# A change to a kernel

A Trainium2 kernel in Tile. Each change is traced through the code before it is run; then its result is given, and at the end why.

## The inputs

From the reference program:

~~~python
D_MODEL = 1024
BATCH = 1
SEQ = 512
DEPTH = 1
CHUNK = 64
D_MIX = D_MODEL
GROUP_W = D_MIX // 4
EPS = 1e-6
SB_HEADS = 4
SB_HEAD_DIM = GROUP_W // SB_HEADS
SB_BLOCK = 128
RG_WIDTH = GROUP_W
RG_BLOCKS = 4
RG_BLOCK_DIM = RG_WIDTH // RG_BLOCKS
RG_CONV = 4
RG_C = 8.0
HG_HEADS = 4
HG_DK = GROUP_W // HG_HEADS
HG_DV = GROUP_W // HG_HEADS
M2_HEADS = 4
M2_HEAD_DIM = GROUP_W // M2_HEADS
M2_GROUPS = 2
M2_STATE = 128
M2_CONV = 4
M2_CONV_DIM = GROUP_W + 2 * M2_GROUPS * M2_STATE
N_EXPERTS = 32
TOP_K = 4
D_FF = D_MODEL
SWIGLU_LIMIT = 7.0
SWIGLU_ALPHA = 1.702
MOE_BLOCK = 128
IN_WIDTHS = ([GROUP_W] * 3
             + [GROUP_W] * 2
             + [GROUP_W] * 4
             + [GROUP_W, M2_CONV_DIM, M2_HEADS])
D_IN = sum(IN_WIDTHS)
kernel_name = "hybrid_sb_rglru_hgrn2_ssd_moe"
_first_inputs = setup_inputs
_narrow_inputs = setup_inputs
~~~

The reference program's inputs, by name, type and shape:

~~~text
x: float32 [1, 512, 1024]
norm_mix_g: float32 [1, 1024]
w_in: float32 [1, 1024, 3332]
sb_norm_g: float32 [1, 256]
rg_conv_w: float32 [1, 4, 256]
rg_conv_b: float32 [1, 256]
rg_wa: float32 [1, 4, 64, 64]
rg_ba: float32 [1, 256]
rg_wx: float32 [1, 4, 64, 64]
rg_bx: float32 [1, 256]
rg_lambda: float32 [1, 256]
rg_norm_g: float32 [1, 256]
hg_lower_bounds: float32 [1, 256]
hg_norm_g: float32 [1, 256]
m2_conv_w: float32 [1, 4, 768]
m2_conv_b: float32 [1, 768]
m2_dt_bias: float32 [1, 4]
m2_a_log: float32 [1, 4]
m2_d: float32 [1, 4]
m2_norm_g: float32 [1, 256]
w_out: float32 [1, 1024, 1024]
norm_ffn_g: float32 [1, 1024]
router_w: float32 [1, 1024, 32]
router_b: float32 [1, 32]
moe_w_gu: float32 [1, 32, 1024, 2048]
moe_b_gu: float32 [1, 32, 2048]
moe_w_down: float32 [1, 32, 1024, 1024]
moe_b_down: float32 [1, 32, 1024]
final_norm_g: float32 [1024]
~~~

## The kernel

This version passes the check below. Parts that the changes do not touch are left out, as marked.

~~~python
import concourse.bass as bass
import concourse.tile as tile
from concourse import mybir
from concourse.bass import ds
from concourse.masks import make_identity
from concourse._compat import with_exitstack
from contextlib import ExitStack
from itertools import islice
import concourse._compat as _compat
def _quiet(msg, *args, **kwargs):
    pass
_compat.warn_once_per_call_stack = _quiet
# ... lines 13 to 17 left out
FR = mybir.dt.float32r
BF = mybir.dt.bfloat16
I32 = mybir.dt.int32
U32 = mybir.dt.uint32
AF = mybir.ActivationFunctionType
OP = mybir.AluOpType
PSUM = bass.MemoryType.PSUM
# ... lines 25 to 31 stand in the diff
       ("m2_conv_b", 6), ("m2_norm_g", 2), ("norm_ffn_g", 8)]
NE, NHV = 32, 13
LIMIT, ALPHA = 7.0, 1.702
RING = 8
NTB = 64
BIG, LL = 7, (0, 8, 15)
GA = [4] + [3] * 6 + [2] + [3] * 8
def moe_consts(tc, a, keep, ra, ident, gcol, bgu, bd):
# ... lines 40 to 58 left out
    nc.vector.tensor_tensor(pc[:, 4:5], pc[:, 4:5], pc[:, 3:4], op=OP.subtract)
    krow = c["krow"] = keep.tile([128, 32], F32, name="krow")
    nc.vector.tensor_scalar(krow, iota[:, 0:32], 0.0, -131072.0, op0=OP.is_equal, op1=OP.mult)
    nc.vector.tensor_tensor(krow, krow, iota[:, 0:32], op=OP.subtract)
# ... lines 63 to 69 left out
    nc.gpsimd.affine_select(tris, of, pattern=[[1, 128]], compare_op=OP.is_gt, fill=0.0, base=0, channel_multiplier=-1)
# ... lines 71 to 83 left out
def moe_biases(tc, a, bp, st):
# ... lines 85 to 87 left out
    bd = bp.tile([96, D], FR, tag="yS", name="bd")
# ... lines 89 to 95 left out
    for f in range(2):
# ... lines 97 to 99 left out
        g.tensor_tensor(b, b, bgu[:, cols], op=OP.subtract)
# ... lines 101 to 121 left out
class Router:
# ... lines 123 to 154 left out
    def bank(r):
        return r.mp.tile([128, 512], F32, name="m")
    def rstd_a(r, o, i_, scale):
        r.nc.scalar.activation(o, i_, AF.Ln, bias=r.eps, scale=scale)
        r.nc.scalar.activation(o, o, AF.Exp, scale=-0.5)
    def rstd_b(r, o, i_, scale, tmp):
        nc = r.nc
        nc.vector.tensor_scalar(i_, i_, scale, EPS, op0=OP.mult, op1=OP.add)
# ... lines 163 to 184 left out
        nc.scalar.activation(xh, h, AF.Square, accum_out=r.ssq[:, i:i + 1])
# ... lines 186 to 238 left out
    def tables(r):
# ... lines 240 to 251 left out
        sc = r.sc = rt.tile([96, 8], F32, name="sc")
# ... lines 253 to 258 left out
        PM = r.PM = rt.tile([96, NTB], F32, name="PM")
# ... lines 260 to 272 left out
    def more(r):
        nc, c, rt = r.nc, r.c, r.tb
        pc, iota, pk, PM, sc = c["pc"], c["iota"], r.pk, r.PM, r.sc
# ... lines 276 to 350 left out
def moe(ctx, tc, a, out, acc, c, ring, first, rt, mp, hp, s2p, bp, sp):
# ... lines 352 to 354 left out
    def bank():
# ... lines 356 to 358 left out
        def __init__(u, col, heavy, base=0):
# ... lines 360 to 411 left out
    def bias(us):
# ... lines 413 to 431 left out
    def gemm1(us, chunk, pre, k):
        W = chunk(k)
# ... lines 434 to 487 left out
    def gemm2(us, chunk, pre, f):
        W = down_tile(chunk, f)
        for u in us:
# ... lines 491 to 495 left out
            elif u.base:
                if f == 1:
                    act_t(u, 0, None)
                if f % 2:
                    for j in range(2):
                        W = down_tile(chunk, f - 1 + j)
# ... lines 502 to 528 left out
    def combine(u):
# ... lines 530 to 532 left out
        sc = pc[:, 0:1] if u.heavy else pc[:, 2:3] if u.base else pc[:, 1:2]
        nc.vector.tensor_scalar(S, p, sc, None, op0=OP.is_equal)
# ... lines 535 to 618 left out
    def loader(n):
        got = dict(enumerate(first)) if n == 0 else {}
        reg = None
        if n:
            col = seq[n][0].col
# ... lines 624 to 692 left out
    def final(after=None):
# ... lines 694 to 697 left out
        ws = []
        for j in range(0, NT, 2):
            for i in (j, j + 1):
                if after is not None:
                    after(i)
                o = wk.tile([128, D], F32, tag="av", name="fsq")
                nc.scalar.activation(o, acc[:, i, :], AF.Square, accum_out=fs[:, i:i + 1])
            v, ri, t_ = (fs[:, 4 * x + j:4 * x + j + 2] for x in range(3))
            rt.rstd_a(ri, v, 1.0 / D)
            ws.append((j, v, ri, t_))
        for j, v, ri, t_ in ws:
# ... lines 709 to 744 left out
def tile_kernel(ctx, tc, a, out):
    nc = tc.nc
    idp = ctx.enter_context(tc.tile_pool(name="idp", bufs=1))
    mp = ctx.enter_context(tc.tile_pool(name="mp", bufs=4, space=PSUM))
    mix_es = ctx.enter_context(ExitStack())
    ra_es = ctx.enter_context(ExitStack())
    mixtp = mix_es.enter_context(tc.tile_pool(name="mixtp", bufs=1))
    br_es = mix_es.enter_context(ExitStack())
    const = br_es.enter_context(tc.tile_pool(name="const", bufs=1))
    ps_es = mix_es.enter_context(ExitStack())
    ps = ps_es.enter_context(tc.tile_pool(name="ps", bufs=4, space=PSUM))
    proj_es = mix_es.enter_context(ExitStack())
    pre = ExitStack()
    prep = pre.enter_context(tc.tile_pool(name="prep", bufs=1))
    uw = proj_es.enter_context(tc.tile_pool(name="uw", bufs=1, side="right"))
    wst = proj_es.enter_context(tc.tile_pool(name="wst", bufs=3, side="right"))
    ctx.enter_context(tc.manual_schedule())
    def pbank():
        return ps.tile([128, 512], F32, name="p")
    def mbank():
        return mp.tile([128, 512], F32, name="m")
    xin = prep.tile([128, NT, D], F32, name="xin")
    for i in range(NT):
# ... lines 768 to 774 stand in the diff
            c0 = blocks[len(loaded)]
            w = wst.tile([128, KD, 260], F32, name="wnat")
            nc.sync.dma_start(w[:, :, 0:256], a["w_in"][0, :, c0:c0 + 256].rearrange("(k p) c -> p k c", p=128))
            if c0 == 512:
                nc.sync.dma_start(w[:, :, 256:260], a["w_in"][0, :, 3328:3332].rearrange("(k p) c -> p k c", p=128))
# ... lines 780 to 799 left out
        for hh in range(2):
            h = 2 * ti + hh
            nc.sync.dma_start(dcol[64 * hh:64 * hh + 64, ti:ti + 1], a["m2_d"][0:1, h:h + 1].to_broadcast([64, 1]))
    wab = const.tile([128, 4, 128], F32, name="wab")
# ... lines 804 to 807 left out
    tiny_t = const.tile([128, 1], F32, name="tiny_t")
    nc.gpsimd.memset(tiny_t, 2.0 ** -62)
    nc.gpsimd.memset(wab, 0.0)
    for ti in range(2):
        for hh in range(2):
            r = slice(64 * hh, 64 * hh + 64)
            nc.sync.dma_start(wab[r, ti, r], a["rg_wa"][0, 2 * ti + hh])
            nc.sync.dma_start(wab[r, 2 + ti, r], a["rg_wx"][0, 2 * ti + hh])
    uH = uw.tile([128, KD, T], FR, name="uH")
    uL = uw.tile([128, KD, T], FR, name="uL")
# ... lines 818 to 820 left out
    nc.scalar.preload_act_table_set("natural_log_exp_and_others")
    pk = [mbank() if k < 4 else pbank() for k in range(KD - 1)]
# ... lines 823 to 825 left out
    for i in range(NT):
        scr = prep.tile([128, D], F32, name="scr", bufs=2)
        ri = rst[:, i:i + 1]
        nc.scalar.activation(scr, xin[:, i, :], AF.Square, accum_out=ssq[:, i:i + 1])
        nc.scalar.activation(ri, ssq[:, i:i + 1], AF.Ln, bias=eps_t, scale=1.0 / D)
        nc.scalar.activation(ri, ri, AF.Exp, scale=-0.5)
        xs.append(prep.tile([128, D], F32, name="xs", bufs=4))
# ... lines 833 to 835 left out
    pg = pbank()
    nc.tensor.transpose(pg[:, :KD], prow0, ident[:KD, :KD])
    nc.vector.tensor_copy(gmix, pg[:, :KD])
    def split_w(w):
        m, n = w.shape[1:]
        wh = wst.tile([128, 1040], FR, name="wh")[:, :m * n].rearrange("p (m n) -> p m n", m=m)
        wl = wst.tile([128, 1040], FR, name="wl")[:, :m * n].rearrange("p (m n) -> p m n", m=m)
        nc.scalar.activation(wh, w, AF.Copy)
        nc.vector.tensor_tensor(wl, w, wh.bitcast(F32), op=OP.subtract)
# ... lines 845 to 847 left out
    class Item:
# ... lines 849 to 865 left out
        def mm(s, half):
            if half == 0 or s.tok is not None:
                s.p = mbank()
            for k in (range(KD) if s.tok is not None else range(4 * half, 4 * half + 4)):
                for q in range(3):
                    u_ = uL if q == 1 else uH
                    if s.tok is None:
                        nc.tensor.matmul(s.p, s.ws[q // 2][:, k, :], u_[:, k, :], start=(k == 0 and q == 0),
                                         stop=(k == KD - 1 and q == 2))
                    else:
                        i = s.tok
                        nc.tensor.matmul(s.p[:, :s.n], u_[:, k, 128 * i:128 * i + 128], s.ws[k // 4][q // 2][:, k % 4, :],
                                         start=(k == 0 and q == 0), stop=(k == KD - 1 and q == 2))
    def split_ahead():
        def room(m):
            held = sum(items[x].parts() for x in range(st_["i"], m))
            for x in range(st_["i"]):
                if items[x].tok is not None and items[x].block == items[st_["i"]].block:
                    return 3 - held - (2 if items[x].j == 0 else 0)
            return 3 - held
        while st_["split"] < min(len(items), st_["i"] + 3) and items[st_["split"]].parts() <= room(st_["split"]):
            items[st_["split"]].split()
            st_["split"] += 1
    def steps():
        while st_["i"] < len(items):
            n = st_["i"]
            s = items[n]
            s.mm(0)
# ... lines 894 to 897 left out
            if s.tok is None:
                s.mm(1)
# ... lines 900 to 903 left out
    def fill(n=1):
        for _ in range(n):
            next(filler, None)
    raw = {}
    def to_raw(name, sl, scale=None):
        def f(s):
            if name not in raw:
                raw[name] = t4(name)
            if scale is None:
                nc.scalar.activation(raw[name][:, sl, :], s.p, AF.Copy)
            else:
                nc.scalar.activation(raw[name][:, sl, :], s.p, AF.Copy, scale=scale)
        return f
    def conv_to(name, sl, xp, wname, nti, bname, j):
        def f(s):
            if name not in raw:
                raw[name] = t4(name)
            dst = raw[name][:, sl, :]
            x_ = xpads[xp][:, 0:T + 3]
            nc.scalar.activation(x_[:, 3:], s.p, AF.Copy)
            nc.scalar.activation(dst, s.p, AF.Identity, bias=col(bname, j), scale=col(wname, 3 * nti + j))
            for k in range(3):
                nc.vector.scalar_tensor_tensor(dst, x_[:, k:k + T], col(wname, k * nti + j), dst, op0=OP.mult, op1=OP.add)
        return f
    def v_dt(s):
        if "va" not in raw:
            raw["va"] = t4("va")
        nc.scalar.activation(raw["va"].rearrange("p i (b c) -> p (i b) c", b=2)[:, s.tok, :], s.p[:, 0:256], AF.Copy)
        nc.vector.tensor_tensor(dtr[:, s.tok, :], s.p[:, 256:260], dtb[:, 0, :], op=OP.add)
    def v_i(s):
        if "vi" not in raw:
            raw["vi"] = t4("vi")
        nc.scalar.activation(raw["vi"].rearrange("p i (b c) -> p (i b) c", b=2)[:, s.tok, :], s.p[:, 0:256], AF.Copy)
    def add(block, *evacs):
        for j, e in enumerate(evacs):
# ... lines 939 to 952 stand in the diff
        if k == 1:
            pk.append(pbank())
            for i in range(NT):
                xT(pk[7], i, 7)
        g = gmix[:, k:k + 1]
        nc.scalar.activation(uH[:, k, :], pk[k], AF.Copy, scale=g)
        nc.vector.scalar_tensor_tensor(uL[:, k, :], pk[k], g, uH[:, k, :].bitcast(F32), op0=OP.mult, op1=OP.subtract)
# ... lines 960 to 968 left out
    nc.gpsimd.affine_select(tri, ones, pattern=[[1, 128]], compare_op=OP.is_ge, fill=0.0, base=0,
                            channel_multiplier=-1)
    restart = const.tile([128, T], F32, name="restart")
    nc.gpsimd.memset(restart, 1.0)
    nc.gpsimd.memset(restart.rearrange("p (c j) -> p c j", j=128)[:, :, 0:1], 0.0)
# ... lines 974 to 979 left out
    def masks():
        nc.vector.tensor_tensor(xx, ii, jj, op=OP.bitwise_xor)
        for lv in (0, 1, 2, 3, 4):
            sh = prep.tile([128, 128], I32, name="sh", bufs=2)
# ... lines 984 to 989 left out
    mixp = br_es.enter_context(tc.tile_pool(name="mixp", bufs=1))
    def t4(name):
        return mixp.tile([128, 2, T], F32, tag="t4", bufs=T4, name=name)
    def t2(name):
        return mixp.tile([128, T], F32, tag="t2", bufs=4, name=name)
    dtr = mixp.tile([128, NT, 4], F32, name="dtr")
    xpads = [mixp.tile([128, T + 4], F32, name=f"xpad{i}") for i in range(2)]
    for xp in xpads:
        nc.gpsimd.memset(xp[:, 0:3], 0.0)
    fill(4)
    pps = pbank()
# ... lines 1001 to 1005 left out
    def col(name, j):
        return par[:, pcol[name] + j:pcol[name] + j + 1]
    AO = (0, 512, None, 896)
    fill(8)
    qT, kT = raw["qT"], raw["kT"]
    units = [(i, hp) for i in range(NT) for hp in range(2)]
    A = [dict(i=i, hp=hp, W=128 * (i + 1)) for i, hp in units]
    aT = []
    def a_z(u):
        i, hp, W = u["i"], u["hp"], u["W"]
        u["p"] = []
        for hh in range(2):
            b = 64 * hh
            p = pbank()
            nc.tensor.matmul(p[:, :W], qT[b:b + 64, hp, 128 * i:128 * i + 128], kT[b:b + 64, hp, :W], start=True, stop=True)
            u["p"].append(p)
    def a_evac(u):
        i, W = u["i"], u["W"]
        u["z"] = z = t4("z")
        for hh in range(2):
            nc.scalar.activation(z[:, hh, :W], u["p"][hh][:, :W], AF.Copy)
        nc.gpsimd.affine_select(z[:, :, 128 * i:W], z[:, :, 128 * i:W], pattern=[[0, 2], [-1, 128]],
                                compare_op=OP.is_gt, fill=-1e5, base=0, channel_multiplier=1)
    def a_keep(u):
        W = u["W"]
        zz = u["z"][:, :, :W]
        u["el"], u["cc"] = t4("el"), t4("cc")
        ee = u["el"][:, :, :W]
        nc.vector.scalar_tensor_tensor(ee, zz, -1.0, zz, op0=OP.mult, op1=OP.min)
        nc.scalar.activation(ee, ee, AF.Exp)
        nc.scalar.activation(ee, ee, AF.Ln, bias=1.0)
        nc.vector.tensor_scalar(u["cc"][:, :, :W], zz, 0.0, None, op0=OP.max)
    def a_scan(u):
        for hh in range(2):
            r_ = lambda t_: t_[:, hh, :u["W"]][:, ::-1]
            nc.vector.tensor_tensor_scan(r_(u["cc"]), r_(u["cc"]), r_(u["el"]), 0.0, op0=OP.add, op1=OP.add)
    def a_exp(u):
        zz = u["z"][:, :, :u["W"]]
        nc.vector.tensor_tensor(zz, zz, u["cc"][:, :, :u["W"]], op=OP.subtract)
        nc.scalar.activation(zz, zz, AF.Exp)
    def ablk(h, j, lo, n):
        return aT[4][:, 256 * h + lo:256 * h + lo + n] if j == 2 else aT[h][:, AO[j] + lo:AO[j] + lo + n]
    def a_tr(u):
        if not aT:
            aT.extend(t4(f"aT{h}").rearrange("p a b -> p (a b)") for h in range(5))
        i = u["i"]
        for hh in range(2):
            p = pbank()
            for j in range(i + 1):
                nc.tensor.transpose(p[:, 128 * j:128 * j + 128], u["z"][:, hh, 128 * j:128 * j + 128], ident)
            for j in range(i + 1):
                o = ablk(2 * u["hp"] + hh, j, 128 * (i - j), 128)
                if hh:
                    nc.vector.tensor_copy(o, p[:, 128 * j:128 * j + 128])
                else:
                    nc.scalar.activation(o, p[:, 128 * j:128 * j + 128], AF.Copy)
    def side(g, n=1):
# ... lines 1063 to 1070 stand in the diff
            sqs.append(t2("sq"))
            nc.scalar.activation(sqs[-1], o, AF.Square)
        yield
        for j, o in enumerate(os):
            if not (mats == "all" and j):
                p = bank()
                if mats == "all":
                    for q, sq in enumerate(sqs):
                        nc.tensor.matmul(p, ones, sq, start=q == 0, stop=q == len(sqs) - 1)
                else:
                    nc.tensor.matmul(p, mats, sqs[j], start=True, stop=True)
                yield
                rr = t2("rr")
                nc.scalar.activation(rr, p, AF.Ln, bias=eps_t, scale=1.0 / cnt)
                nc.scalar.activation(rr, rr, AF.Exp, scale=-0.5)
            m = t2("mm")
# ... lines 1087 to 1094 stand in the diff
    lbx = par[:, c0:c0 + 2]
    nc.vector.tensor_tensor(lb[:, 0, :], lbx, lbx, op=OP.subtract)
    nc.scalar.activation(lb[:, 0, :], lb[:, 0, :], AF.Exp)
    nc.vector.reciprocal(lb[:, 1, :], lb[:, 0, :])
    nc.vector.tensor_tensor(lb[:, 0, :], lb[:, 0, :], lb[:, 1, :], op=OP.mult)
    nc.vector.tensor_tensor(lb[:, 0, :], lb[:, 0, :], lb[:, 0, :], op=OP.subtract)
    nc.vector.tensor_scalar(lb[:, 1, :], lb[:, 0, :], -1.0, 1.0, op0=OP.mult, op1=OP.add)
# ... lines 1102 to 1104 left out
    def d_small():
        dv = dtr.rearrange("p i h -> p (i h)")
        nc.vector.scalar_tensor_tensor(de, dv, -1.0, dv, op0=OP.mult, op1=OP.min)
        nc.scalar.activation(de, de, AF.Exp)
        nA = dtb[:, 2, :]
        nc.scalar.activation(nA, dtb[:, 1, :], AF.Exp)
        yield
        nc.vector.tensor_scalar(dw_, de, 1.0, None, op0=OP.add)
        nc.scalar.activation(dl, dw_, AF.Ln)
        nc.vector.tensor_scalar(ddw, dw_, -1.0, None, op0=OP.add)
        nc.vector.tensor_scalar(dz0, ddw, 0.0, None, op0=OP.is_equal)
        nc.vector.tensor_tensor(ddw, ddw, dz0, op=OP.add)
        nc.vector.reciprocal(ddw, ddw)
        yield
        nc.vector.tensor_tensor(dl, dl, dz0, op=OP.add)
        nc.vector.tensor_tensor(dl, dl, ddw, op=OP.mult)
        nc.vector.tensor_tensor(dl, dl, de, op=OP.mult)
        nc.vector.scalar_tensor_tensor(dt, dv, 0.0, dl, op0=OP.max, op1=OP.add)
        nc.vector.scalar_tensor_tensor(da.rearrange("p (i h) -> p i h", h=4), dt.rearrange("p (i h) -> p i h", h=4), -1.0,
                                       nA[:, None, :].to_broadcast([128, NT, 4]), op0=OP.mult, op1=OP.mult)
        yield
        p = mbank()
        nc.tensor.matmul(p[:, 0:16], tri, da, start=True, stop=True)
        nc.tensor.matmul(p[:, 16:32], ones, da, start=True, stop=True)
        yield
        nc.vector.tensor_copy(cs, p[:, 0:16])
        nc.vector.tensor_copy(tot, p[:, 16:32])
        nc.vector.tensor_tensor(rem, tot, cs, op=OP.subtract)
        nc.vector.tensor_tensor(rem2[:, 0:12], rem[:, 0:12], tot[:, 4:16], op=OP.add)
        nc.vector.tensor_tensor(rem3[:, 0:8], rem2[:, 0:8], tot[:, 8:16], op=OP.add)
        yield
        p = mbank()
        nc.tensor.transpose(p[:16, 0:128], cs, ident)
        yield
        nc.vector.tensor_copy(csT, p[:16, 0:128])
        yield
    def rg_const():
        lam = raw["lam"] = mixp.tile([128, 3, 2], F32, name="lam")
        c = pcol["rg_lambda"]
        lx = par[:, c:c + 2]
        nc.vector.scalar_tensor_tensor(lam[:, 0, :], lx, -1.0, lx, op0=OP.mult, op1=OP.min)
        nc.scalar.activation(lam[:, 0, :], lam[:, 0, :], AF.Exp)
        w, dw, z0 = (mixp.tile([128, 2], F32, name=f"lw{i}") for i in range(3))
        l = lam[:, 1, :]
        nc.vector.tensor_scalar(w, lam[:, 0, :], 1.0, None, op0=OP.add)
        nc.scalar.activation(l, w, AF.Ln)
        yield
        nc.vector.tensor_scalar(dw, w, -1.0, None, op0=OP.add)
        nc.vector.tensor_scalar(z0, dw, 0.0, None, op0=OP.is_equal)
        nc.vector.tensor_tensor(l, l, z0, op=OP.add)
        nc.vector.tensor_tensor(dw, dw, z0, op=OP.add)
        nc.vector.reciprocal(dw, dw)
        nc.vector.tensor_tensor(l, l, dw, op=OP.mult)
        nc.vector.tensor_tensor(l, l, lam[:, 0, :], op=OP.mult)
        nc.vector.tensor_scalar(w, lx, 0.0, -1.0, op0=OP.min, op1=OP.mult)
        nc.vector.tensor_tensor(l, l, w, op=OP.add)
# ... lines 1161 to 1261 stand in the diff
            dd = t4("dd")
            G_ = bl(cG)
            nc.vector.tensor_tensor(bl(dd), G_, G_[:, :, m - 1:m].to_broadcast([128, T // m, 2 * m]), op=OP.subtract)
            nc.scalar.activation(ex.rearrange("p i (b j) -> p (i b) j", j=m), bl(dd)[:, :, m:], AF.Exp)
            nc.scalar.activation(ey.rearrange("p i (b j) -> p (i b) j", j=m), bl(dd)[:, :, :m], AF.Exp, scale=-1.0)
        return ex, ey
    def c_qk(lv, ex, ey):
        if lv == 0:
            ev = lambda t_: t_.rearrange("p i (b two) -> p i b two", two=2)
            nc.gpsimd.tensor_copy(ev(Q)[:, :, :, 0], ev(cq)[:, :, :, 0])
            nc.gpsimd.tensor_copy(ev(K)[:, :, :, 0], ev(ck)[:, :, :, 0])
            nc.vector.tensor_tensor(ev(Q)[:, :, :, 1], ev(cq)[:, :, :, 1], ex, op=OP.mult)
            nc.vector.tensor_tensor(ev(K)[:, :, :, 1], ev(ck)[:, :, :, 1], ey, op=OP.mult)
        else:
            m = 1 << lv
# ... lines 1277 to 1282 stand in the diff
            for hh in range(2):
                p = pbank()
                pv = p.rearrange("p (x t) -> p x t", t=128)
                b = 64 * hh
                for c2 in range(2):
                    for ti in range(2):
                        t0 = 128 * (2 * cp + c2)
                        nc.tensor.matmul(pv[:, 2 * c2 + ti, :], K[b:b + 64, ti, t0:t0 + 128], Q[b:b + 64, ti, t0:t0 + 128],
                                         start=True, stop=True)
                out_.append((sc[hh][:, cp], pv))
        return out_
    def c_post(lv, out_):
        for dst, pv in out_:
# ... lines 1296 to 1299 left out
            elif lv == 5:
                nc.scalar.activation(dst[0:32, :, 32:64], pv[0:32, :, 32:64], AF.Copy)
                nc.scalar.activation(dst[64:96, :, 96:128], pv[64:96, :, 96:128], AF.Copy)
            else:
                nc.scalar.activation(dst[0:64, :, 64:128], pv[0:64, :, 64:128], AF.Copy)
    LT = []
    LO = lambda h, j, lo, n: LT[4][:, 256 * h + lo:256 * h + lo + n] if j == 2 else LT[h][:, AO[j] + lo:AO[j] + lo + n]
    def d_decay(h):
        pr = mbank()
# ... lines 1309 to 1312 left out
        for j in range(NT):
            nc.vector.tensor_scalar(LO(h, j, 0, 128), pr[:, 128 * j:128 * j + 128], cs[:, 4 * j + h:4 * j + h + 1], 0.0,
                                    op0=OP.subtract, op1=OP.min)
        for j in range(NT):
            for i in range(j + 1, NT):
                bias = (rem, rem2, rem3)[i - j - 1]
                nc.scalar.activation(LO(h, j, 128 * (i - j), 128), pr[:, 128 * i:128 * i + 128], AF.Exp,
                                     bias=bias[:, 4 * j + h:4 * j + h + 1])
        for j in range(NT):
            nc.scalar.activation(LO(h, j, 0, 128), LO(h, j, 0, 128), AF.Exp)
            nc.gpsimd.affine_select(LO(h, j, 0, 128), LO(h, j, 0, 128), pattern=[[1, 128]], compare_op=OP.is_ge,
                                    fill=0.0, base=0, channel_multiplier=-1)
        yield
    def decays():
# ... lines 1327 to 1335 stand in the diff
    b4 = lambda t_: t_.rearrange("p i (c j) -> p (i c) j", j=128)
    for lv in range(7):
        o_ = c_mm(lv)
        if lv < 6:
            c_qk(lv + 1, *exy)
        c_post(lv, o_)
        if lv < 5:
# ... lines 1343 to 1349 stand in the diff
            ring = ctx.enter_context(tc.tile_pool(name="ring", bufs=RING, side="right"))
            s2p = ctx.enter_context(tc.tile_pool(name="s2p", bufs=6, side="right"))
            won = []
            for k in range(0, KD, 2):
                w = ring.tile([128, 2048], F32, name="wch")
                nc.sync.dma_start(w.rearrange("p (j f) -> p j f", j=2),
                                  a["w_out"][0, 128 * k:128 * k + 256, :].rearrange("(j p) f -> p j f", p=128))
                won += [w[:, 0:1024], w[:, 1024:2048]]
            for _ in range(3):
                w = ring.tile([128, 2048], F32, name="wch")
                LT.extend((w[:, 0:1024], w[:, 1024:2048]))
# ... lines 1361 to 1366 stand in the diff
            nc.vector.tensor_tensor(b4(dl_), b4(cG)[:, :, 127:128].to_broadcast([128, 8, 128]), b4(cG), op=OP.subtract)
            nc.scalar.activation(dl_, dl_, AF.Exp)
            side(sL, 4)
        if lv == 5:
            nc.vector.tensor_copy(gl, eG.rearrange("p i (c j) -> p i c j", j=128)[:, :, :, 127])
            nc.vector.tensor_tensor(dl_, dl_, ck, op=OP.mult)
            nc.vector.tensor_tensor(eG, eG, cq, op=OP.mult)
            qh = eG
            side(sL, 4)
        fill(1)
    def wo_half(n, c2, keep):
        if keep is not None:
            if c2 == 0:
                keep.append(ring.tile([128, 2048], FR, tag="wch", name="wos"))
            woH, woL = (keep[-1][:, 1024 * c2 + 512 * x:1024 * c2 + 512 * x + 512] for x in range(2))
        else:
            woH = s2p.tile([128, 512], FR, tag="s2", name="woH")
            woL = s2p.tile([128, 512], FR, tag="s2", name="woL")
        w = won[n][:, 512 * c2:512 * c2 + 512]
        nc.scalar.activation(woH, w, AF.Copy)
# ... lines 1387 to 1400 stand in the diff
                yield
            while m <= n - (lag(n) if lag else 0) or n == N - 1 and m < N:
                wo_mm(ps_[1][todo[m][1]], i0 + 1, todo[m][0], todo[m][1], *ws[m])
                m += 1
                if n == N - 1 and lag is not None:
# ... lines 1406 to 1424 stand in the diff
    def d_score(g, j):
        n = T - 128 * j
        p = mbank()
        nc.tensor.matmul(p[:, :n], xc[2 + g][:, 128 * j:128 * j + 128], xc[4 + g][:, 128 * j:], start=True, stop=True)
        return p
    def d_loop():
        pscore = d_score(0, 0)
        for i2 in range(2):
            p = mbank()
            for i in range(2):
                for ti in range(2):
                    nc.tensor.transpose(p[:, 256 * i + 128 * ti:256 * i + 128 * ti + 128],
                                        xc[ti][:, 128 * (2 * i2 + i):128 * (2 * i2 + i) + 128], ident)
# ... lines 1438 to 1441 left out
        for x, (g, j) in enumerate(gj):
            n = T - 128 * j
            if j == 0:
                po = mbank()
# ... lines 1446 to 1454 left out
            if j == NT - 1:
                if g == 0:
                    raw["y"] = t4("y")
                y = raw["y"][:, g, :]
                nc.vector.scalar_tensor_tensor(y, xc[g], dcol[:, g:g + 1], po, op0=OP.mult, op1=OP.add)
                nc.vector.tensor_tensor(y, y, zg[:, g, :], op=OP.mult)
# ... lines 1461 to 1463 left out
    oC = [pbank(), pbank()]
    for c in range(NT):
        t0 = 128 * c
        if c < NT - 1:
            pt = pbank()
# ... lines 1469 to 1471 left out
            nc.scalar.activation(kn, pt[:, 0:256], AF.Copy)
        for ti in range(2):
            for hh in range(2):
                h = 2 * ti + hh
                o = oC[ti][64 * hh:64 * hh + 64, t0:t0 + 128]
                nc.tensor.matmul(o, vi[:, c, 64 * h:64 * h + 64], sc[hh][:, c // 2, 2 * (c % 2) + ti, :],
                                 start=True, stop=c == 0)
            if c:
                for hh in range(2):
# ... lines 1481 to 1487 stand in the diff
            for ti in range(2):
                for hh in range(2):
                    h = 2 * ti + hh
                    nc.tensor.matmul(pu[64 * hh:64 * hh + 64, 64 * ti:64 * ti + 64], kn[:, 64 * h:64 * h + 64],
                                     vi[:, c, 64 * h:64 * h + 64], start=True, stop=True)
            for ti in range(2):
                if c == 0:
                    nc.vector.tensor_copy(st[:, ti, :], pu[:, 64 * ti:64 * ti + 64])
                else:
# ... lines 1497 to 1513 stand in the diff
    ps_es.close()
    br_es.close()
    hp = ctx.enter_context(tc.tile_pool(name="hp", bufs=2, space=PSUM))
    accp = ctx.enter_context(tc.tile_pool(name="accp", bufs=1, side="right"))
    tb = ctx.enter_context(tc.tile_pool(name="tb", bufs=1, side="right"))
    ra = ra_es.enter_context(tc.tile_pool(name="ra", bufs=1, side="right"))
# ... lines 1520 to 1522 left out
    side(th0, 100)
# ... lines 1524 to 1529 left out
    hh_ = [hp.tile([128, 1024], F32, name="h") for _ in range(2)]
    pb = [[h_[:, 0:512], h_[:, 512:1024]] for h_ in hh_]
    th1 = wo_steps(pb, 2, lambda n: min(LAG, 3 + 2 * ((n + 2) // 4)))
    side(th1, 2)
    residual(pa[0], 0)
    residual(pa[1], 1)
    t0, t1 = rt.tile(0), rt.tile(1)
    g0 = rt.gather0()
    for n in range(14):
        side(th1)
        if n % 2:
            side(t0)
            if n > 1:
                side(t1)
    side(t0, 100)
    side(t1, 100)
    residual(pb[0], 2)
    t2_, t3_ = rt.tile(2), None
    for x in ORD:
        if x == "w":
            side(th1)
        elif x == "a":
            side(t2_)
        elif x == "g":
            side(g0)
        elif x == "r":
            side(th1, 100)
            mix_es.close()
            sp = ctx.enter_context(tc.tile_pool(name="sp", bufs=3))
            while len(first) < RING - 1:
                first.append(moe_chunk(nc, ring, a, None, len(first)))
            h3 = hp.tile([128, 1024], F32, name="h")
            t3_ = rt.tile(3, [h3[:, 0:512], h3[:, 512:1024]])
            residual(pb[1], 3)
        else:
            side(t3_)
    while len(first) < RING:
        first.append(moe_chunk(nc, ring, a, None, len(first)))
    ra_es.close()
    moe(tc, a, out, acc, mc, ring, first, rt, mp, hp, s2p, bp, sp)
_INS = ["x", "norm_mix_g", "w_in", "sb_norm_g", "rg_conv_w", "rg_conv_b", "rg_wa", "rg_ba", "rg_wx", "rg_bx",
        "rg_lambda", "rg_norm_g", "hg_lower_bounds", "hg_norm_g", "m2_conv_w", "m2_conv_b", "m2_dt_bias", "m2_a_log",
        "m2_d", "m2_norm_g", "w_out", "norm_ffn_g", "router_w", "router_b", "moe_w_gu", "moe_b_gu", "moe_w_down",
        "moe_b_down", "final_norm_g"]
def kernel(**inputs):
    import numpy as _np
    import concourse.bacc as _bacc
    from concourse.bass_utils import run_bass_kernel_spmd as _run
# ... lines 1578 to 1588 left out
~~~

## The check

Each version is built for the chip and then run in the instruction-level simulator with its race detector on. The run must end, and the outputs must be finite and agree with the reference within bounds. A version can fail by a data race, a semaphore race, a deadlock, NaN or inf, wrong values, a read of memory that it has not written, or a refusal by the build. The simulator fills memory that was never written with NaN and refuses most reads of bytes that still belong to an earlier tile. Tile gives a tile its slot at its first write; tiles of one tag take their slots in the order in which the code first writes them, while other ready work may be reordered; a deadlock over slots is found when the kernel is built.

## Change 1, to the kernel above

~~~diff
--- before.py
+++ after.py
@@ -25,7 +25,8 @@
 T, D, KD, NT = 512, 1024, 8, 4
 EPS = 1e-6
 T4 = 17
-LAG = 8
+LAG = 5
+AH0, AH1 = 2, 2
 ORD = 'wawgwgwawgawgwarbabbabggbbgg'
 PAR = [("sb_norm_g", 2), ("rg_conv_w", 8), ("rg_conv_b", 2), ("rg_ba", 2), ("rg_bx", 2),
        ("rg_lambda", 2), ("rg_norm_g", 2), ("hg_lower_bounds", 2), ("hg_norm_g", 2), ("m2_conv_w", 24),
@@ -768,7 +769,7 @@
         nc.sync.dma_start(xin[:, i, :], a["x"][0, 128 * i:128 * (i + 1), :])
     prow0 = prep.tile([KD, 128], F32, name="prow0")
     nc.sync.dma_start(prow0, a["norm_mix_g"].rearrange("o (r p) -> (o r) p", p=128))
-    blocks = [0, 256, 512, 1536, 1280, 1792, 2048, 768, 1024, 2304, 2560, 2816, 3072]
+    blocks = [0, 256, 1536, 1280, 512, 768, 1024, 2304, 2048, 1792, 2560, 2816, 3072]
     loaded = []
     def load_block():
         if len(loaded) < len(blocks):
@@ -939,14 +940,14 @@
             items.append(Item(block, j, e, j if len(evacs) == 4 else None))
     add(0, to_raw("qT", 0, 0.125), to_raw("qT", 1, 0.125))
     add(1, to_raw("kT", 0), to_raw("kT", 1))
-    add(2, v_dt, v_dt, v_dt, v_dt)
-    add(3, to_raw("cf", 0), to_raw("cf", 1))
-    add(4, to_raw("cq", 0), to_raw("cq", 1))
-    add(5, v_i, v_i, v_i, v_i)
-    add(6, to_raw("cg", 0), to_raw("cg", 1))
-    add(7, *(conv_to("bx", j, j, "rg_conv_w", 2, "rg_conv_b", j) for j in range(2)))
-    add(8, to_raw("bg", 0), to_raw("bg", 1))
-    add(9, to_raw("zg", 0), to_raw("zg", 1))
+    add(2, to_raw("cf", 0), to_raw("cf", 1))
+    add(3, to_raw("cq", 0), to_raw("cq", 1))
+    add(4, v_dt, v_dt, v_dt, v_dt)
+    add(5, *(conv_to("bx", j, j, "rg_conv_w", 2, "rg_conv_b", j) for j in range(2)))
+    add(6, to_raw("bg", 0), to_raw("bg", 1))
+    add(7, to_raw("zg", 0), to_raw("zg", 1))
+    add(8, to_raw("cg", 0), to_raw("cg", 1))
+    add(9, v_i, v_i, v_i, v_i)
     for x in range(3):
         add(10 + x, *(conv_to(f"xc{x}", j, j, "m2_conv_w", 6, "m2_conv_b", 2 * x + j) for j in range(2)))
     for k in range(KD):
@@ -1063,8 +1064,11 @@
         for _ in range(n):
             if next(g, "end") == "end":
                 return
-    mH = mixtp.tile([128, KD, T], FR, name="mH")
-    mL = mixtp.tile([128, KD, T], FR, name="mL")
+    mHL = [[mixtp.tile([128, 4, T], FR, name=f"m{x}") for x in "HL"], None]
+    def m_(x, k):
+        return mHL[k // 4][x][:, k % 4, :]
+    def bt(name):
+        return mixtp.tile([128, 4, T], F32, tag="mcd", bufs=2, name=name)
     def norm_out(os, mats, cnt, gname, k0, gates=None, bank=mbank):
         sqs = []
         for o in os:
@@ -1087,8 +1091,8 @@
             nc.vector.scalar_tensor_tensor(m, o, col(gname, j), rr, op0=OP.mult, op1=OP.mult)
             if gates is not None:
                 nc.vector.tensor_tensor(m, m, gates[j], op=OP.mult)
-            nc.scalar.activation(mH[:, k0 + j, :], m, AF.Copy)
-            nc.vector.tensor_tensor(mL[:, k0 + j, :], m, mH[:, k0 + j, :].bitcast(F32), op=OP.subtract)
+            nc.scalar.activation(m_(0, k0 + j), m, AF.Copy)
+            nc.vector.tensor_tensor(m_(1, k0 + j), m, m_(0, k0 + j).bitcast(F32), op=OP.subtract)
             yield
     lb = const.tile([128, 2, 2], F32, name="lb")
     c0 = pcol["hg_lower_bounds"]
@@ -1161,101 +1165,13 @@
         nc.vector.tensor_scalar(lam[:, 2, :], l, 8.0, None, op0=OP.mult)
         nc.vector.tensor_scalar(lam[:, 1, :], lam[:, 2, :], -1.0, None, op0=OP.mult)
         yield
-    sD, rc = d_small(), rg_const()
-    a_z(A[0])
-    a_evac(A[0])
-    for n in range(8):
-        u = A[n]
-        if n < 7:
-            a_z(A[n + 1])
-        a_keep(u)
-        fill(2)
-        a_scan(u)
-        if n < 7:
-            a_evac(A[n + 1])
-        a_exp(u)
-        fill(1)
-        if n:
-            a_tr(A[n - 1])
-        side(sD)
-        side(rc)
-    cf, cq = raw["cf"], raw["cq"]
-    nc.scalar.activation(cf, cf, AF.Sigmoid)
-    sg = t4("sg")
-    nc.scalar.activation(sg, cq, AF.Sigmoid)
-    fill(1)
-    a_tr(A[7])
-    for j in range(2):
-        nc.vector.tensor_scalar(cf[:, j, :], cf[:, j, :], lb[:, 1, j:j + 1], lb[:, 0, j:j + 1], op0=OP.mult, op1=OP.add)
-    ck, cG = t4("ck"), t4("cG")
-    nc.gpsimd.tensor_scalar(ck, cf, -1.0, 1.0, op0=OP.mult, op1=OP.add)
-    nc.vector.tensor_tensor(cq, cq, sg, op=OP.mult)
-    fill(1)
-    nc.scalar.preload_act_table_set("natural_log_exp_and_others")
-    for j in range(2):
-        nc.scalar.activation(cf[:, j, :], cf[:, j, :], AF.Ln, bias=tiny_t)
-        nc.vector.tensor_tensor_scan(cG[:, j, :], restart, cf[:, j, :], 0.0, op0=OP.mult, op1=OP.add)
-    va = raw["va"].rearrange("p i (b c) -> p (i b) c", b=2)
-    oA = t4("oA")
-    for hp in range(2):
-        p = pbank()
-        for j in range(NT):
-            for hh in range(2):
-                h = 2 * hp + hh
-                nc.tensor.matmul(p[64 * hh:64 * hh + 64, 128 * j:], va[:, j, 64 * h:64 * h + 64],
-                                 ablk(h, j, 0, T - 128 * j), start=j == 0, stop=j == NT - 1)
-        nc.scalar.activation(oA[:, hp, :], p, AF.Copy)
-    nA = norm_out([oA[:, 0, :], oA[:, 1, :]], "all", 256, "sb_norm_g", 0)
-    cg = raw["cg"]
-    vi = raw["vi"].rearrange("p i (b c) -> p (i b) c", b=2)
-    def b_all():
-        bx, bg, lam = raw["bx"], raw["bg"], raw["lam"]
-        t1 = t4("t1")
-        nc.scalar.activation(t1, bg, AF.Square)
-        nc.vector.tensor_scalar(t1, t1, 0.044715, 1.0, op0=OP.mult, op1=OP.add)
-        nc.vector.tensor_tensor(t1, t1, bg, op=OP.mult)
-        yield
-        brr, big, bth = t4("brr"), t4("big"), t4("bth")
-        for j in range(2):
-            for x, (o, bn) in enumerate(((brr, "rg_ba"), (big, "rg_bx"))):
-                p = mbank()
-                nc.tensor.matmul(p, wab[:, 2 * x + j, :], bx[:, j, :], start=True, stop=True)
-                nc.scalar.activation(o[:, j, :], p, AF.Sigmoid, bias=col(bn, j))
-        yield
-        for j in range(2):
-            nc.scalar.activation(bth[:, j, :], brr[:, j, :], AF.Tanh, scale=lam[:, 2, j:j + 1])
-        nc.scalar.activation(t1, t1, AF.Sigmoid, scale=1.5957691216057308)
-        nc.vector.tensor_tensor(big, big, bx, op=OP.mult)
-        nc.vector.tensor_tensor(bg, bg, t1, op=OP.mult)
-        yield
-        for j in range(2):
-            nc.scalar.activation(brr[:, j, :], brr[:, j, :], AF.Exp, scale=lam[:, 1, j:j + 1])
-        mu = t4("mu")
-        nc.vector.tensor_tensor(mu, brr, brr, op=OP.mult)
-        nc.vector.scalar_tensor_tensor(bth, mu, 1.0, bth, op0=OP.add, op1=OP.mult)
-        yield
-        nc.scalar.activation(bth, bth, AF.Sqrt)
-        nc.scalar.preload_act_table_set("natural_log_exp_and_others")
-        yield
-        nc.vector.memset(bth[:, :, 0:1], 1.0)
-        nc.vector.tensor_tensor(big, big, bth, op=OP.mult)
-        for j in range(2):
-            nc.vector.tensor_tensor_scan(bth[:, j, :], brr[:, j, :], big[:, j, :], 0.0, op0=OP.mult, op1=OP.add)
-        yield
-        nc.vector.tensor_tensor(bth, bth, bg, op=OP.mult)
-        raw["hs"] = bth
-        yield
-    sc = [t4(f"sc{hh}").rearrange("p a (x t) -> p a x t", t=128) for hh in range(2)]
-    Q, K = t4("qb"), t4("kb")
-    for tt_ in (Q, K):
-        nc.gpsimd.memset(tt_, 0.0)
     def c_dec(lv):
         ex = t2("ex").rearrange("p (i b) -> p i b", i=2)
         ey = t2("ey").rearrange("p (i b) -> p i b", i=2)
         if lv == 0:
             ev = lambda t_: t_.rearrange("p i (b two) -> p i b two", two=2)
-            nc.scalar.activation(ex, ev(cf)[:, :, :, 1], AF.Exp)
-            nc.scalar.activation(ey, ev(cf)[:, :, :, 1], AF.Exp, scale=-1.0)
+            nc.scalar.activation(ex, ev(cG)[:, :, :, 1], AF.Exp)
+            nc.scalar.activation(ey, ev(cG)[:, :, :, 1], AF.Exp, scale=-1.0)
         else:
             m = 1 << lv
             bl = lambda t_: t_.rearrange("p i (b j) -> p (i b) j", j=2 * m)
@@ -1277,6 +1193,99 @@
             bl = lambda t_: t_.rearrange("p i (b j) -> p (i b) j", j=2 * m)
             nc.vector.tensor_tensor(bl(Q)[:, :, m:], bl(cq)[:, :, m:], ex.rearrange("p i (b j) -> p (i b) j", j=m), op=OP.mult)
             nc.vector.tensor_tensor(bl(K)[:, :, :m], bl(ck)[:, :, :m], ey.rearrange("p i (b j) -> p (i b) j", j=m), op=OP.mult)
+    sD, rc = d_small(), rg_const()
+    a_z(A[0])
+    a_evac(A[0])
+    for n in range(8):
+        u = A[n]
+        if n < 7:
+            a_z(A[n + 1])
+        a_keep(u)
+        fill(2)
+        a_scan(u)
+        if n < 7:
+            a_evac(A[n + 1])
+        a_exp(u)
+        fill(1)
+        if n:
+            a_tr(A[n - 1])
+        if n > 2:
+            side(sD, 1 + (n > 5))
+        side(rc)
+        if n == 2:
+            cf, cq = raw["cf"], raw["cq"]
+            nc.scalar.activation(cf, cf, AF.Sigmoid)
+            nc.scalar.activation(cq, cq, AF.Silu)
+            nc.scalar.preload_act_table_set("natural_log_exp_and_others")
+            fill(2)
+            cG = t4("cG")
+            for j in range(2):
+                nc.vector.tensor_scalar(cf[:, j, :], cf[:, j, :], lb[:, 1, j:j + 1], lb[:, 0, j:j + 1], op0=OP.mult, op1=OP.add)
+        if n == 3:
+            nc.scalar.activation(cG, cf, AF.Ln, bias=tiny_t)
+            nc.gpsimd.tensor_scalar(cf, cf, -1.0, 1.0, op0=OP.mult, op1=OP.add)
+        if n == 4:
+            exy = c_dec(0)
+        if n == 5:
+            for j in range(2):
+                nc.vector.tensor_tensor_scan(cG[:, j, :], restart, cG[:, j, :], 0.0, op0=OP.mult, op1=OP.add)
+    ck = cf
+    fill(1)
+    a_tr(A[7])
+    Q, K = t4("qb"), t4("kb")
+    for tt_ in (Q, K):
+        nc.gpsimd.memset(tt_, 0.0)
+    c_qk(0, *exy)
+    exy = c_dec(1)
+    fill(1)
+    va = raw["va"].rearrange("p i (b c) -> p (i b) c", b=2)
+    oA = t4("oA")
+    for hp in range(2):
+        p = pbank()
+        for j in range(NT):
+            for hh in range(2):
+                h = 2 * hp + hh
+                nc.tensor.matmul(p[64 * hh:64 * hh + 64, 128 * j:], va[:, j, 64 * h:64 * h + 64],
+                                 ablk(h, j, 0, T - 128 * j), start=j == 0, stop=j == NT - 1)
+        nc.scalar.activation(oA[:, hp, :], p, AF.Copy)
+    nA = norm_out([oA[:, 0, :], oA[:, 1, :]], "all", 256, "sb_norm_g", 0)
+    cg = raw["cg"]
+    vi = raw["vi"].rearrange("p i (b c) -> p (i b) c", b=2)
+    def b_all():
+        bx, bg, lam, zg = raw["bx"], raw["bg"], raw["lam"], raw["zg"]
+        b0, b1 = bt("b0"), bt("b1")
+        brr, big, bth, mu = b0[:, 0:2, :], b0[:, 2:4, :], b1[:, 0:2, :], b1[:, 2:4, :]
+        for j in range(2):
+            for x, (o, bn) in enumerate(((brr, "rg_ba"), (big, "rg_bx"))):
+                p = mbank()
+                nc.tensor.matmul(p, wab[:, 2 * x + j, :], bx[:, j, :], start=True, stop=True)
+                nc.scalar.activation(o[:, j, :], p, AF.Sigmoid, bias=col(bn, j))
+        for j in range(2):
+            nc.scalar.activation(bth[:, j, :], brr[:, j, :], AF.Tanh, scale=lam[:, 2, j:j + 1])
+        nc.scalar.preload_act_table_set("natural_log_exp_and_others")
+        nc.gpsimd.tensor_tensor(big, big, bx, op=OP.mult)
+        yield
+        nc.scalar.activation(zg, zg, AF.Silu)
+        nc.scalar.activation(cg, cg, AF.Silu)
+        nc.scalar.activation(bg, bg, AF.Gelu_apprx_tanh)
+        nc.scalar.preload_act_table_set("natural_log_exp_and_others")
+        yield
+        for j in range(2):
+            nc.scalar.activation(brr[:, j, :], brr[:, j, :], AF.Exp, scale=lam[:, 1, j:j + 1])
+        nc.gpsimd.tensor_tensor(mu, brr, brr, op=OP.mult)
+        nc.vector.scalar_tensor_tensor(bth, mu, 1.0, bth, op0=OP.add, op1=OP.mult)
+        yield
+        nc.scalar.activation(bth, bth, AF.Sqrt)
+        nc.scalar.preload_act_table_set("natural_log_exp_and_others")
+        nc.vector.memset(bth[:, :, 0:1], 1.0)
+        nc.gpsimd.tensor_tensor(big, big, bth, op=OP.mult)
+        yield
+        for j in range(2):
+            nc.vector.tensor_tensor_scan(bth[:, j, :], brr[:, j, :], big[:, j, :], 0.0, op0=OP.mult, op1=OP.add)
+        nc.gpsimd.tensor_tensor(bth, bth, bg, op=OP.mult)
+        yield
+        yield from norm_out([bth[:, 0, :], bth[:, 1, :]], "all", 256, "rg_norm_g", 2)
+    sc = [t4(f"sc{hh}").rearrange("p a (x t) -> p a x t", t=128) for hh in range(2)]
     def c_mm(lv):
         out_ = []
         for cp in range(2):
@@ -1327,9 +1336,7 @@
         for h in range(4):
             yield from d_decay(h)
     sL = decays()
-    exy = c_dec(0)
-    c_qk(0, *exy)
-    exy = c_dec(1)
+    sB = b_all()
     side(nA)
     fill(1)
     gl = mixp.tile([128, 2, NT], F32, name="gl")
@@ -1343,7 +1350,9 @@
             exy = c_dec(lv + 2)
         fill(1)
         side(nA)
-        fill(2)
+        fill(1)
+        side(sB)
+        fill(1)
         if lv == 3:
             fill(100)
             proj_es.close()
@@ -1361,6 +1370,11 @@
             hg = ring.tile([128, 2048], F32, name="wch")
             bp = ctx.enter_context(tc.tile_pool(name="bp", bufs=1, side="right"))
         if lv == 4:
+            zg, xcs = raw["zg"], [raw[f"xc{x}"] for x in range(3)]
+            xc = [xcs[i // 2][:, i % 2, :] for i in range(6)]
+            for x in (1, 2, 0):
+                nc.scalar.activation(xcs[x], xcs[x], AF.Silu)
+            nc.scalar.preload_act_table_set("natural_log_exp_and_others")
             eG = t4("eG")
             nc.scalar.activation(eG, cG, AF.Exp)
             dl_ = t4("dd")
@@ -1387,14 +1401,14 @@
         nc.vector.tensor_tensor(woL, w, woH.bitcast(F32), op=OP.subtract)
         return woH, woL
     def wo_mm(p, i, k, c2, woH, woL):
-        for q, (mm, ww) in enumerate(((mH, woH), (mH, woL), (mL, woH))):
-            nc.tensor.matmul(p, mm[:, k, 128 * i:128 * i + 128], ww, start=(k == 0 and q == 0), stop=(k == KD - 1 and q == 2))
+        for q, (x, ww) in enumerate(((0, woH), (0, woL), (1, woH))):
+            nc.tensor.matmul(p, m_(x, k)[:, 128 * i:128 * i + 128], ww, start=(k == 0 and q == 0), stop=(k == KD - 1 and q == 2))
     def wo_steps(ps_, i0, lag=None):
         todo = [(k, c2) for k in range(KD) for c2 in range(2)]
         N = len(todo)
         ws, keep, m = [], None if lag is None else [], 0
         for n in range(N):
-            while len(ws) < min(n + 2, N):
+            while len(ws) < min(n + 1 + (AH0 if lag is None else AH1), N):
                 ws.append(wo_half(*todo[len(ws)], keep))
             wo_mm(ps_[0][todo[n][1]], i0, todo[n][0], todo[n][1], *ws[n])
             if n == N - 1 and lag is not None:
@@ -1406,19 +1420,8 @@
                     yield
             if n < N - 1 or lag is None:
                 yield
-    zg, xcs = raw["zg"], [raw[f"xc{x}"] for x in range(3)]
-    xc = [xcs[i // 2][:, i % 2, :] for i in range(6)]
-    sB = b_all()
-    for x in (1, 2, 0):
-        sg = t4("sg")
-        nc.scalar.activation(sg, xcs[x], AF.Sigmoid)
-        nc.vector.tensor_tensor(xcs[x], xcs[x], sg, op=OP.mult)
-    for g_ in (zg, cg):
-        sg = t4("sg")
-        nc.scalar.activation(sg, g_, AF.Sigmoid)
-        nc.gpsimd.tensor_tensor(g_, g_, sg, op=OP.mult)
     bgu, bd = moe_biases(tc, a, bp, hg)
-    side(sB)
+    side(sB, 100)
     st = mixp.tile([128, 2, 64], F32, name="st")
     xd = t4("xd").rearrange("p a (b h c) -> p (a b) h c", b=2, c=64)
     oD = []
@@ -1481,7 +1484,6 @@
                     b = 64 * hh
                     o = oC[ti][b:b + 64, t0:t0 + 128]
                     nc.tensor.matmul(o, st[b:b + 64, ti, :], qh[b:b + 64, ti, t0:t0 + 128], start=False, stop=True)
-        side(sB)
         side(dD)
         if c < NT - 1:
             pu = pbank()
@@ -1497,17 +1499,14 @@
                     nc.vector.scalar_tensor_tensor(st[:, ti, :], st[:, ti, :], gl[:, ti, c:c + 1],
                                                    pu[:, 64 * ti:64 * ti + 64], op0=OP.mult, op1=OP.add)
         side(dD)
-    side(sB)
     side(dD, 100)
-    side(sB, 100)
-    hs = raw["hs"]
+    mHL[1] = [mixtp.tile([128, 4, T], FR, tag="mcd", bufs=2, name=f"m{x}2") for x in "HL"]
     pa = [[mbank() for _ in range(2)] for _ in range(2)]
     th0 = wo_steps(pa, 0)
-    nB = norm_out([hs[:, 0, :], hs[:, 1, :]], "all", 256, "rg_norm_g", 2, bank=pbank)
     nC = norm_out(oC, blk64, 64, "hg_norm_g", 4, gates=[cg[:, 0, :], cg[:, 1, :]], bank=pbank)
     nD = norm_out(oD, ones, 128, "m2_norm_g", 6, bank=pbank)
     first = []
-    for g in (nB, nC, nD):
+    for g in (nC, nD):
         for _ in range(5):
             side(g)
             side(th0)
~~~

### Trace

1. Hunks in order.
   - LAG goes from 8 to 5, and AH0 and AH1 are 2.
   - The order of `blocks` and the `add` calls change together.
   - mH and mL become `mHL`: two [128,4,T] tiles plus two slots of tag "mcd" in mixtp.
   - `norm_out` writes through `m_`.
   - The cf/cq/cG work moves into the A loop, with ck aliasing cf and cG scanned in place.
   - Q and K, `c_dec(0)`, `c_qk(0)` and `c_dec(1)` move earlier.
   - `b_all` is rewritten on b0/b1, uses gpsimd more, and ends in the rg norm.
   - `side(sB)` joins the level loop, and the xc Silu moves to lv 4.
   - `wo_steps` looks one half further ahead, and nB leaves the final list.

2. Does each block still meet its columns? The old pairs were 512 v_dt, 1536 cf, 1280 cq, 1792 vi, 2048 cg, 768 bx, 1024 bg and 2304 zg. The new list has index 2=1536 cf, 3=1280 cq, 4=512 v_dt, 5=768 bx, 6=1024 bg, 7=2304 zg, 8=2048 cg and 9=1792 vi. All agree. The four extra dt columns load on `if c0 == 512`, which follows the block. Where `s.n` is chosen is left out, so whether it goes by column or by index is not visible.

3. Are the raw tiles written before they are looked up? The yield sites are partly left out. The two-half form suggests two steps per feature item and one per token item. Then q, k, cf and cq end at step 16, v_dt at 20, bx at 24, bg at 28, zg at 32, cg at 36 and vi at 40.
   - Fills before the A loop give 12. At n=2 the three more per trip give 21, so `raw["cf"], raw["cq"]` exist.
   - Step 20 precedes the first `side(sD, ...)` at n=3.
   - Through n=7 the total is 12+24+2=38. Two single fills give 40 before `vi = raw["vi"]...`, so cg is written and vi's tile exists.
   - `fill(100)` at lv 3 covers xc at lv 4.

4. d_small needs seven advances to reach the write of csT. n=3,4,5 give one each, and n=6,7 give `1 + (n > 5)` = 2 each, total 7. cs, rem and csT are therefore written before the decays. rg_const has three yields and eight sides, so lam exists.

5. Values of the c branch.
   - cf becomes f at n=2. At n=3 cG = Ln(f + tiny), then `nc.gpsimd.tensor_scalar(cf, cf, -1.0, 1.0...)` makes 1-f in place. The write after the ACT read is on tracked tiles, so Tile orders it.
   - At n=4 `ev(cG)[:, :, :, 1]` is still the unscanned log, as cf was in the old code. The scan comes at n=5 and waits for that read.
   - The scan's output equals its data1 position by position, and restart is memset before.
   - `ck = cf` then holds 1-f, which `c_qk` reads. `c_dec(1)` reads the scanned cG. The old numbers are kept.

6. Do 17 t4 slots suffice? Live sets in code order:
   - n=4: q,k,cf,cq,va,bx,bg, aT0-3, cG, z4,z5 = 14 at the end.
   - n=5: el and cc give 16, zg gives 17. The scan frees el before z6 (17). cc5 goes, then aT4 gives 17, and z4 goes: 16.
   - n=6: `a_z(A[n + 1])` for A[7] is the last read of qT and kT, so 14 remain. el and cc give 16. el goes and z7 gives 16. cc goes and cg gives 16.
   - n=7: cf,cq,va,bx,bg,zg,cg,cG, aT0-4 = 13. z6,z7 = 15, el,cc = 17.

7. Step 37, the second of `fill(2)` at n=7, may be vi's first write, an eighteenth tile. Can it ever get a slot? el7 is last read by `a_scan(u)`, a Vector instruction that needs neither vi nor its bank. ACT can wait while Vector runs the scan. A cycle would need a Vector instruction ahead of the scan that waits on ACT work behind the vi copy. Only a weight split placed after the evacuation in that step could be one, and its place is left out. This stays a residual risk.

8. Later t4 counts.
   - After `a_tr(A[7])` 14 are live. Q and K give 16, and dd in c_dec(1) gives 17 and is freed. oA then gives 17.
   - The oA matmuls free va and the five aT tiles before sc0/sc1. xc0-2 bring it to 16, or 17 with dd, and bx (lv 0) and oA (lv 2) leave early.
   - At lv 4, eG and dd fit after `b_all` needs no t4.

9. t2 has four slots. `side(nA)` holds two sq beside exy, which is four. `c_qk(lv + 1, *exy)` frees exy before the next `c_dec`, as before. sB's squares start at its sixth advance, lv 5, after the last exy is read. The tail then needs two sq, rr and mm.

10. b_all operands. b0 and b1 are [128,4,T] F32, and each half is first written by a Sigmoid, Tanh or mult before any read. GpSimd touches SBUF only: big, bx, brr, mu, bth, bg. PSUM p is read by ACT. bth[0] is memset after Sqrt and before `big*bth`. Silu and Gelu_apprx_tanh restate the sigmoid products. The Trainium skill's page "ScalarE: Activation LUTs" says a back-end pass puts a table load before every activation that needs one, so the preload order cannot leave a wrong set active.

11. Does the mcd reuse collide? `side(sB, 100)` ends every read of b0/b1. mH2/mL2 are first written in nC, later in code, and Tile orders the reuse. m_ for k=0,1 (nA) and 2,3 (sB) uses mHL[0], while k=4..7 uses mHL[1], set before nC runs. The total is 2x8+2x8 KiB = 32 KiB, equal to the old 2x16.

12. Are the mixed inputs written before wo_mm? nC needs five advances and gets five while th0 does halves 0-4. During nD, th0 does halves 5-9, and half 8 reads k=4, already written. k=6,7 follow after nD ends.

13. s2 has six slots. With `n + 1 + AH0`, three halves live make six tiles. Half n+2 is allocated after the matmuls of half n-1 are issued, so it exactly fits. In th1 keep tile j is allocated at n=2j-2 with halves up to 2j-8 done: five live against 3+floor(j/2) slots, 5 at j=4. At j=3 it is four against four. The sixteenth advance still ends pb[0] before `residual(pb[0], 2)`.

14. PSUM. `mbank` in the level loop serves the filler items, nA, sB and the decay banks, at most four at once. With pa holding all four, nC and nD use pbank, where oC holds two of four.

15. Weighing. No certain fault is met. The riskiest access is vi's slot at n=7, closed by the scan that frees el7 unless an unseen split sits between. The next is the b0/b1 reuse, closed by `side(sB, 100)`. A deadlock over t4 is the main alternative. The forecast is that the version passes.

Verdict before the run: it passes the check (chance of passing: 72 in 100).

### Result

The version passed the check.

## Why change 1 passed

A near version read memory that it had not written, or went out of bounds:

~~~text
RuntimeError: Attempt to read data for sbuf tensor dtr_279 (id: 55) accessed memory that's potentially conflicting with
  - xin_81 (line 767, id: 6)
~~~

From that version to this one:

~~~diff
--- before.py
+++ after.py
@@ -1210,5 +1210,6 @@
         if n:
             a_tr(A[n - 1])
-        side(sD)
+        if n > 2:
+            side(sD, 1 + (n > 5))
         side(rc)
         if n == 2:
~~~

The change moves `v_dt` from the third block to the fifth, and `v_dt` is what writes `dtr`. `d_small` reads `dtr` on its first advance (`dv = dtr.rearrange(...)`, then the `scalar_tensor_tensor` on `dv`). If a feature item takes two filler steps and a token item one, the matmuls of the `v_dt` items run at steps 17 to 20, and `v_dt` itself one step later, at 18 to 21. In the old order the matmuls ran at steps 9 to 12 and `v_dt` at 10 to 13, inside the 15 given by `fill(4)`, `fill(8)` and the three of n=0, so `side(sD)` at n=0 was safe there.

The near version kept that bare `side(sD)`. At n=0 only 12+3=15 steps have been issued, so no `v_dt` had written `dtr`. Its message names `dtr_279` and bytes that conflict with `xin_81`: the read found space last held by the `prep` tile `xin`. It does not name the reading instruction; the first one in `d_small` is the likely reader.

`if n > 2:` delays the first advance to n=3, where 12+9+2+3=26 steps have been issued. `side(sD, 1 + (n > 5))` then makes up the lost advances: 1+1+1+2+2=7, exactly the count that reaches the write of `csT`. The deciding rule comes from code order plus the checker's message: a tile must be written before a Vector instruction reads it.

On a chip. No chip run of this version is shown, and a pass in the simulator leaves that open.

The trace in hindsight. The forecast was right. Step 3 decided it: the v_dt items end at step 20 and their last write comes one step later, before the first `side(sD, ...)` at n=3; step 4 adds the seven advances. A false statement in step 4: "rg_const has three yields". The printed body has two, one after `nc.scalar.activation(l, w, AF.Ln)` and one after the `lam[:, 1, :]` line; eight sides still suffice. Step 3 rested on left-out lines for two steps per feature item, and step 13's ring count follows from the printed `RING = 8` and the printed `wch` tiles, with hg counted as still live, provided that the left-out lines take no further ring tile. The pass settles step 7's doubt: no slot deadlock at vi's first write. It also settles, for the build, step 2's doubt about `s.n`.

To carry over. When a work list drained by a filler is reordered, count the filler steps issued before each consumer's first read of what the moved item writes, and recount the generator advances if the consumer starts later.
